# A change to a kernel

A Trainium2 kernel in raw Bass. Each change is traced through the code before it is run; then its result is given, and at the end why.

## The inputs

From the reference program:

~~~python
D_MODEL = 1024
BATCH = 1
SEQ = 256
DEPTH = 2
GRID_W = 64
CTX_LEN = 256
N_MOD = 9
D_FF = 2816
EPS = 1e-6
ROPE_BASE = 10000.0
RET_WIDTH = D_MODEL // 2
RET_HEADS = 4
RET_HEAD_DIM = RET_WIDTH // RET_HEADS
RET_CHUNK = 128
S5_WIDTH = D_MODEL - RET_WIDTH
S5_GROUP = 16
S5_GROUPS = S5_WIDTH // S5_GROUP
S5_STATE = 64
S5_DT_MIN = 0.001
S5_DT_MAX = 0.1
AB_IN_WIDTH = 4 * RET_WIDTH + S5_WIDTH
NA_HEADS = 16
NA_HEAD_DIM = D_MODEL // NA_HEADS
NA_KH_MAX = 8
NA_KW = 16
NA_QBLOCK_W = 16
NA_KSPAN_W = 2 * NA_KW
NEG_INF = -1e30
kernel_name = "hybrid_retention_s5_natten_macaron_dit"
~~~

The reference program's inputs, by name, type and shape:

~~~text
x: float32 [1, 256, 1024]
c: float32 [1, 1024]
ctx: float32 [1, 256, 1024]
c_ctx: float32 [1024]
w_mod: float32 [2, 1024, 9216]
b_mod: float32 [2, 9216]
norm_g: float32 [2, 3, 1024]
ffn_w1: float32 [2, 2, 1024, 5632]
ffn_w2: float32 [2, 2, 2816, 1024]
w_in_ab: float32 [1, 1024, 2560]
w_out_ab: float32 [1, 1024, 1024]
ret_decay_logit: float32 [1, 2, 4]
s5_lam_re: float32 [1, 2, 32, 64]
s5_lam_im: float32 [1, 2, 32, 64]
s5_log_dt: float32 [1, 2, 32]
s5_b_re: float32 [1, 2, 32, 64, 16]
s5_b_im: float32 [1, 2, 32, 64, 16]
s5_c_re: float32 [1, 2, 32, 16, 64]
s5_c_im: float32 [1, 2, 32, 16, 64]
s5_d: float32 [1, 512]
s5_glu_w: float32 [1, 512, 512]
s5_glu_b: float32 [1, 512]
na_w_qkv: float32 [1, 1024, 3072]
na_w_o: float32 [1, 1024, 1024]
na_rpb: float32 [1, 16, 15, 31]
final_g: float32 [1024]
~~~

## The kernel

This version passes the check below. Parts that the changes do not touch are left out, as marked.

~~~python
from contextlib import ExitStack
import numpy as np
import concourse.bass as bass
from concourse import mybir
F32 = mybir.dt.float32
F32R = mybir.dt.float32r
ALU = mybir.AluOpType
ACT = mybir.ActivationFunctionType
AX = mybir.AxisListType
P = 128
D = 1024
KT = D // P
NCTX = 256
NLAT = 256
T = NCTX + NLAT
HALVES = ((0, 0, NCTX), (1, NCTX, T))
FF = 2816
BLOCKS = (12, 10)
N_MOD = 9
GRID_W = 64
NH = 16
# ... lines 22 to 35 left out
BASE, SIZE, ORDER = {}, {}, []
# ... lines 37 to 41 left out
TILES = _n
# ... lines 43 to 53 left out
PIECES = 12
# ... lines 55 to 59 left out
TWO_PI = float(np.nextafter(np.float32(2 * np.pi), np.float32(0)))
# ... lines 61 to 63 left out
C_IDENT, C_SWAP, C_COS, C_SIN, C_STEP, C_WINDOW = 0, 128, 256, 512, 768, 896
C_END = 960
# ... lines 66 to 92 left out
def weight_tiles(x):
    tiles = np.zeros((TILES, P, 2048), np.float32)
# ... lines 95 to 106 left out
    put("glu", column_tiles(x["s5_glu_w"][0], 256))
    put("ab_out", column_tiles(x["w_out_ab"][0], 256))
    qkv = column_tiles(x["na_w_qkv"][0], 256)
    for n, segment in enumerate(("na_q", "na_k", "na_v")):
# ... lines 111 to 113 left out
def laid_out(x):
    out = {"tiles": weight_tiles(x)}
# ... lines 116 to 140 left out
    p, hd, r, c = np.ogrid[0:P, 0:NH, 0:6, 0:GRID_W]
    at = hd * RELH * RELW + (5 - p // GRID_W + r) * RELW - 48 + p % GRID_W + c
    rpb = x["na_rpb"].reshape(-1)
# ... lines 144 to 149 stand in the diff
            return ctx.enter_context(nc.semaphore(name))
        def sbuf(name, shape, dt=F32, scope=ctx):
            return scope.enter_context(nc.sbuf_tensor(name, shape, dt))
        const = sbuf("const", [P, C_END])
# ... lines 154 to 178 left out
        scaled = sbuf("scaled", [P, 2, T])
        normed = sbuf("normed", [P, 2, T])
# ... lines 181 to 189 left out
        with ExitStack() as ffn:
            g_hi = sbuf("g_hi", [P, BLOCKS[0], T], F32R, ffn)
            g_lo = sbuf("g_lo", [P, BLOCKS[0], T], F32R, ffn)
            sil = sbuf("sil", [P, 2, T], F32, ffn)
            gated = sbuf("gated", [P, 2, T], F32, ffn)
# ... lines 195 to 202 left out
            out_t = sbuf("out_t", [P, KT, NLAT], F32, end)
        with ExitStack() as even:
# ... lines 205 to 211 stand in the diff
                wb = sbuf("wb", [P, 4, 2, 4, 32], F32, s5)
                kt = sbuf("kt", [P, 2, 2, P], F32, s5)
                prod = sbuf("prod", [P, 1024], F32, s5)
# ... lines 215 to 226 left out
            with ExitStack() as ret:
                decay = sbuf("decay", [P, 3, 2, 512], F32, ret)
                sig = sbuf("sig", [P, 4, T], F32, ret)
                hstd = sbuf("hstd", [P, 16], F32, ret)
                hrstd = sbuf("hrstd", [P, 16], F32, ret)
# ... lines 232 to 238 stand in the diff
        with ExitStack() as na:
            q_t = sbuf("q_t", [P, KT, NLAT], F32, na)
# ... lines 241 to 246 left out
            bias = sbuf("bias", [P, NH, 6, GRID_W], F32, na)
        const_in, ident_in, columns_in, cond_in = sem("const_in"), sem("ident_in"), sem("columns_in"), sem("cond_in")
        set_done = sem("set_done")
        cond_ready = sem("cond_ready")
        w_in = [sem("w_in0"), sem("w_in1")]
        hi_ready, lo_ready, hi_half = sem("hi_ready"), sem("lo_ready"), sem("hi_half")
        pe_done = sem("pe_done")
        ps_free = [sem("ps_free0"), sem("ps_free1")]
        mod_in = [sem("mod_in0"), sem("mod_in1")]
        h_in = [sem(f"h_in{n}") for n in range(KT // 2)]
        start_in = [sem(f"start_in{n}") for n in range(KT)]
        start_even, start_hi, start_lo = sem("start_even"), sem("start_hi"), sem("start_lo")
        start_product, start_copied, start_turned = sem("start_product"), sem("start_copied"), sem("start_turned")
        start_gain = sem("start_gain")
        mod_summed, mod_ready = sem("mod_summed"), sem("mod_ready")
        sil_ready, g_split = sem("sil_ready"), sem("g_split")
        sq_ready, sq_summed = sem("sq_ready"), sem("sq_summed")
        total_ready, std_ready = sem("total_ready"), sem("std_ready")
        rstd_ready, rstd_spread = sem("rstd_ready"), sem("rstd_spread")
        scaled_ready, a_hi_ready = sem("scaled_ready"), sem("a_hi_ready")
        a_ready, gain_ready = sem("a_ready"), sem("gain_ready")
        half_done, h_half, sq_part, half_summed = sem("half_done"), sem("h_half"), sem("sq_part"), sem("half_summed")
        open_hi, open_lo = sem("open_hi"), sem("open_lo")
        g_hi_ready, normed_lat = sem("g_hi_ready"), sem("normed_lat")
        dve_chain = sem("dve_chain")
        final_ready = sem("final_ready")
        s5_sem = {n: sem("s5_" + n) for n in (
            "rows", "loads", "skip", "act", "tanh", "sin", "b", "pads", "us_act", "wprod", "w", "cprod", "c", "present",
            "ang", "magic", "frac", "abs", "tables", "turned", "vt", "v", "kmm", "k", "rot", "z", "rates", "scan",
            "back", "x", "y", "gelu")}
        ret_sem = {n: sem("ret_" + n) for n in (
            "loads", "gam_in", "qk", "swapped", "rope", "gam", "exp1", "slope", "least", "cross", "exp2", "mask", "s", "p", "o",
            "osq", "kept", "gated", "sum", "std", "rstd", "spread", "mixed", "cast", "mix", "y_split", "ymix")}
        na_sem = {n: sem("na_" + n) for n in (
            "bias", "masked", "s", "added", "max", "exp", "recip", "scaled", "turned", "copied", "o",
            "hi", "mix")}
# ... lines 283 to 288 stand in the diff
        FFN_AT = [slice(t0, T) for t0 in FFN_T0[:3]] + [LAST_AT]
        NORM_T0 = (0, 0, 0, 0, 0, NCTX, NCTX)
        AFTER_NORM = ("ffn0.up0", "s5_in", "ffn1.up0", "ffn2.up0", "na_k", "ffn3.up0")
        def split_halves(segment, n):
            return n - BASE["ffn3.up0"] - 1 if segment.startswith("ffn3") else None
        def width(segment):
            if "down" in segment:
                return BLOCKS[int(segment[-1])] * P
            return 4 * 256 if segment == "glu" else 2048
        def g_base(segment):
            return 22 * int(segment[3]) + (BLOCKS[0] if segment.endswith("1") else 0)
# ... lines 300 to 322 left out
        NORM_BESIDE = {"ffn0.down1": 1, "ab_out": 2, "ffn1.down1": 3, "ffn2.down1": 4, "na_out": 5, "ffn3.down1": 6}
        def norm_first(norm):
            return 0 if norm == 0 else (KT - 1 if "down" in last_h_tile(norm) else KT - 2)
        def last_h_tile(norm):
            return {1: "ffn0.down1", 2: "ab_out", 3: "ffn1.down1", 4: "ffn2.down1", 5: "na_out", 6: "ffn3.down1"}[norm]
        vt = sq[:].rearrange("p s (n j) -> p s n j", n=4)
        rot = scaled[:].rearrange("p n (d r j) -> p n d r j", d=2, r=2)
        back = normed[:].rearrange("p n (d r j) -> p n d r j", d=2, r=2)
        zs = sq_acc[:].rearrange("p (d r j) -> p d r j", d=2, r=2)
        lgam = pt[:, 31, 0:8]
        log_rates = cond_k[:].rearrange("p k v -> p (k v)")
# ... lines 334 to 340 stand in the diff
        xs = stat[:].rearrange("p (n d r x) -> p n d r x", n=2, d=2, r=2)
        block = ctx.enter_context(nc.Block())
# ... lines 343 to 351 left out
        def piece_at(segment, it, slot):
            if segment == "ffn0.up0" and not early(it, 1) and not (isinstance(it, int) and it == 5):
                return 2 * it + slot - 2
            if segment == "ffn0.up1" and early(it, 2):
# ... lines 356 to 372 left out
        def c_products(engine, b, to, x):
            qd = slice(4 * b, 4 * b + 4)
            for n, (p, z) in enumerate(x):
                c = c_in[:, p, qd, :].rearrange("p c (a k) -> p c a k", a=1).broadcast_to([P, 4, 4, 16])
                l = pows[:, z, qd, :].rearrange("p c (n a) -> p c n a", a=1).broadcast_to([P, 4, 4, 16])
                ins = engine.tensor_tensor(to[n].rearrange("p (c n k) -> p c n k", c=4, n=4), c, l, ALU.mult)
# ... lines 379 to 388 left out
            return x[:, b % 2, 2 * ql:2 * ql + 2, :].rearrange("p d (a j) -> p d a j", a=1).broadcast_to([P, 2, 2, P])
        def mixer_loads(sp, segment):
# ... lines 391 to 399 stand in the diff
                sp.wait_ge(ret_sem["ymix"], 4)
                sp.dma_start(cond[:].rearrange("p v c -> p (v c)"), i["cond"]).then_inc(cond_in, 16)
            if segment in BIAS_BESIDE:
                sp.wait_ge(pe_done, BASE["na_k"])
                n = 8 * BIAS_BESIDE.index(segment)
                sp.dma_start(bias[:, n:n + 8].rearrange("p h r c -> p (h r c)"), i["na_bias"][:, n * 384:(n + 8) * 384]
                             ).then_inc(na_sem["bias"], 16)
        @block.sync
        def _(sp):
# ... lines 409 to 419 left out
                src = i["tiles"][bass.ds(n, 1), :, 0:size].rearrange("a p c -> (a p) c")
                sp.dma_start(w_raw[:, slot, 0:size], src).then_inc(w_in[slot], 16)
            def store_piece(p):
                sp.wait_ge(piece_hi, p + 1)
                sp.dma_start(parts[bass.ds(p, 1), 0].rearrange("a p c -> (a p) c"), piece_high.bitcast(F32)).then_inc(piece_stored, 16)
                sp.wait_ge(piece_lo, p + 1)
                sp.dma_start(parts[bass.ds(p, 1), 1].rearrange("a p c -> (a p) c"), piece_low.bitcast(F32)).then_inc(piece_stored, 16)
# ... lines 427 to 437 left out
            def retention_input():
                fetch_weights(BASE["ret_in"] + 1, 2048, 1)
                sp.wait_ge(piece_stored, 32 * PIECES)
# ... lines 441 to 444 left out
                        sp.dma_start(w_raw[:, j - 2, 0:width("glu")], i["tiles"][BASE["glu"] + j - 2, :, 0:width("glu")]
                                     ).then_inc(w_in[j - 2], 16)
            def body(segment, it, last):
                for slot in range(2):
                    n = BASE[segment] + 2 * it + slot
                    if segment == "glu" and slot == 0:
                        continue
                    if early(n, 1):
                        pass
                    elif not (last and slot):
                        fetch_weights(n + 1, width(segment), 1 - slot)
                    elif segment_of(BASE[segment] + SIZE[segment]):
                        fetch_weights(n + 1, width(segment_of(BASE[segment] + SIZE[segment])), 0)
                    fetch_mod(segment, it, slot)
                    p = piece_at(segment, it, slot)
                    if p is not None:
                        if not early(p, 1) and not (isinstance(p, int) and p == 8):
                            store_piece(p - 1)
                        load_piece(p)
                    elif segment == "ffn0.up0" and not early(it, 5) and slot == 0:
# ... lines 465 to 470 stand in the diff
            sp.dma_start(columns[:], i["columns"]).then_inc(columns_in, 16)
# ... lines 472 to 474 left out
            sp.dma_start(const[:, C_IDENT:C_IDENT + P], i["const"][:, C_IDENT:C_IDENT + P]).then_inc(ident_in, 16)
# ... lines 476 to 482 left out
            sp.dma_start(const[:, P:C_END], i["const"][:, P:C_END]).then_inc(const_in, 16)
            sp.dma_start(cond[:].rearrange("p v c -> p (v c)"), i["cond"]).then_inc(cond_in, 16)
            for segment in ORDER:
# ... lines 486 to 491 stand in the diff
                if segment == "ffn0.up0":
                    sp.wait_ge(mod_ready, FIRST_UNITS)
                if segment == "ffn0.down1":
                    sp.wait_ge(mod_ready, 32)
                    sp.dma_start(b_raw[:].rearrange("p n c k -> p (n c k)"), i["s5_b"]).then_inc(s5_sem["loads"], 16)
                    sp.dma_start(c_in[:].rearrange("p n c k -> p (n c k)"), i["s5_c"]).then_inc(s5_sem["loads"], 16)
                peeled = segment in ("ffn0.up0", "ffn0.up1")
                if peeled:
# ... lines 500 to 505 stand in the diff
                if its > 1:
                    body(segment, its - 1, True)
# ... lines 508 to 512 left out
        def _(act):
            passed = [0]
            def split_hi(n, size, slot, count=1, half=None):
# ... lines 516 to 519 left out
                if half is not None:
                    nc.scalar.activation(w_hi[:, slot, 0:b], w_raw[:, slot, 0:b], ACT.Copy).then_inc(hi_half, 1)
                nc.scalar.activation(w_hi[:, slot, b:size], w_raw[:, slot, b:size], ACT.Copy).then_inc(hi_ready, count)
            def piece_to_high(p):
                if p is not None:
# ... lines 525 to 527 left out
                    else:
                        act.wait_ge(piece_stored, 32 * p)
                    nc.scalar.activation(piece_high, piece_raw, ACT.Copy).then_inc(piece_hi, 1)
            def up(segment):
                t0 = FFN_T0[int(segment[3])]
                opens = segment in AFTER_NORM
                def finish(it, slot):
                    act.wait_ge(pe_done, BASE[segment] + 2 * it + slot + 1)
                    nc.scalar.activation(sil[:, slot, t0:T], ps[slot][:, 0, t0:T], ACT.Silu).then_inc(sil_ready, 1)
                    act.wait_ge(ps_free[slot], BASE[segment] // 2 + it + 1)
                    g = g_hi[:, bass.ds(2 * it + slot, 1), FFN_AT[int(segment[3])]].rearrange("p a t -> p (a t)")
                    nc.scalar.activation(g, gated[:, slot, t0:T], ACT.Copy).then_inc(g_hi_ready, 1)
                def body(it, last):
                    for slot in range(2):
                        nxt = width(segment) if not (last and slot) else width(segment_of(BASE[segment] + SIZE[segment]))
                        split_hi(BASE[segment] + 2 * it + slot + 1, nxt, 1 - slot,
                                 half=split_halves(segment, BASE[segment] + 2 * it + slot + 1))
                        finish(it, slot)
                        piece_to_high(piece_at(segment, it, slot))
                if opens:
# ... lines 548 to 550 left out
                    if segment in ("ffn0.up0", "ffn1.up0"):
                        act.wait_ge(cond_in, 16 if segment == "ffn0.up0" else 32)
# ... lines 553 to 572 left out
            def down(segment):
                nxt = segment_of(BASE[segment] + SIZE[segment])
                k_norm = NORM_BESIDE.get(segment)
                tiles = SIZE[segment]
                def step(t, slot, first=False):
                    if segment == "ab_out" and t == 0:
                        pass
                    elif not (isinstance(t, int) and t == tiles - 1):
                        split_hi(BASE[segment] + t + 1, width(segment), 1 - slot, half=split_halves(segment, BASE[segment] + t + 1))
                    elif nxt:
                        split_hi(BASE[segment] + t + 1, width(nxt), 0, half=split_halves(segment, BASE[segment] + t + 1))
                    if k_norm and not first:
                        if "down" in segment:
                            square(k_norm, t - 1, 1 - slot)
# ... lines 587 to 598 stand in the diff
                    with act.Fori(1, tiles // 2 - 1) as it:
                        for slot in range(2):
# ... lines 601 to 608 stand in the diff
            def halved_norm(k_norm):
                n = BASE[AFTER_NORM[k_norm]]
                last = range(norm_first(k_norm), KT)
# ... lines 612 to 620 left out
                def root(half):
                    act.wait_ge(total_ready, PART_BASE[k_norm] + half + 1)
                    nc.scalar.activation(std[:, 2 * half:2 * half + 2], total[:, 2 * half:2 * half + 2], ACT.Sqrt,
                                         bias=eps[:, 0:1]).then_inc(std_ready, 1)
                def high(k, half):
                    b, e = HALVES[half][1:]
                    act.wait_ge(scaled_ready, made(k_norm, k, half))
                    nc.scalar.activation(a_hi[:, k, b:e], ahead[k % 4][:, b:e], ACT.Identity,
                                         bias=modv[:, col(k_norm, 0) + k, half:half + 1]).then_inc(a_hi_ready, 1)
# ... lines 630 to 637 left out
                nc.scalar.activation(w_hi[:, 1, 0:1024], w_raw[:, 1, 0:1024], ACT.Copy).then_inc(open_hi, 1)
# ... lines 639 to 641 left out
                nc.scalar.activation(w_hi[:, 1, 1024:2048], w_raw[:, 1, 1024:2048], ACT.Copy).then_inc(hi_ready, 1)
# ... lines 643 to 645 left out
            def norm(k_norm):
# ... lines 647 to 660 left out
                for k in range(KT):
                    act.wait_ge(scaled_ready, KT * PART_BASE[k_norm] + k + 1)
                    nc.scalar.activation(a_hi[:, k, LAST_AT], ahead[k % 4][:, NCTX:T], ACT.Identity,
                                         bias=modv[:, col(k_norm, 0) + k, 1:2]).then_inc(a_hi_ready, 1)
            def begin():
                def start_rows(m):
# ... lines 667 to 669 left out
                    nc.scalar.activation(start_row[:, m % 2, :], bank[m % 2][:, 0:2 * P], ACT.Copy).then_inc(start_copied, 1)
# ... lines 671 to 675 left out
                for n in range(KT // 2):
# ... lines 677 to 679 left out
                    nc.scalar.activation(scaled[:, n % 2, :], h[:, 2 * n, :], ACT.Square).then_inc(start_even, 1)
                act.wait_ge(total_ready, 1)
                nc.scalar.activation(std[:], total[:], ACT.Sqrt, bias=eps[:, 0:1]).then_inc(std_ready, 1)
                start_rows(0)
                act.wait_ge(w_in[0], 16)
                nc.scalar.activation(w_hi[:, 0, 0:512], w_raw[:, 0, 0:512], ACT.Copy).then_inc(start_hi, 1)
                nc.scalar.activation(w_hi[:, 0, 512:2048], w_raw[:, 0, 512:2048], ACT.Copy).then_inc(hi_ready, 1)
                for k in range(KT):
                    act.wait_ge(scaled_ready, k + 1)
                    act.wait_ge(start_gain, k + 1)
                    for half, b, e in HALVES:
                        ins = nc.scalar.activation(a_hi[:, k, b:e], scaled[:, k % 2, b:e], ACT.Identity,
                                                   bias=modv[:, k, half:half + 1], scale=gain[:, half, k:k + 1])
# ... lines 693 to 695 left out
                    nc.scalar.activation(normed[:, k % 2, NCTX:T], scaled[:, k % 2, NCTX:T], ACT.Identity,
                                         bias=modv[:, k, 1:2], scale=gain[:, 1, k:k + 1]).then_inc(normed_lat, 1)
# ... lines 698 to 700 left out
                    if p is not None:
                        if p == 0:
                            act.wait_ge(w_in[1], 16)
# ... lines 704 to 709 stand in the diff
                    act.wait_ge(S["act"], 1)
                    nc.scalar.activation(q_("t"), q_("r"), ACT.Tanh, scale=0.5).then_inc(S["tanh"], 1)
                if t == 1:
                    act.wait_ge(S["act"], 2)
                    nc.scalar.activation(q_("t"), q_("a"), ACT.Tanh, scale=0.5).then_inc(S["tanh"], 1)
                    nc.scalar.activation(q_("sin"), q_("u"), ACT.Sin, scale=TWO_PI).then_inc(S["sin"], 1)
                    nc.scalar.activation(q_("shalf"), q_("u"), ACT.Sin, scale=TWO_PI / 2).then_inc(S["sin"], 1)
                if t == 2:
                    act.wait_ge(ret_sem["gam"], 1)
                    nc.scalar.activation(lg[1], lg[0], ACT.Exp, scale=-1.0).then_inc(ret_sem["exp1"], 1)
                if t == 3:
                    act.wait_ge(ret_sem["exp1"], 1)
                    nc.scalar.activation(lg[2], lg[1], ACT.Ln, bias=ones[:, 0:1]).then_inc(ret_sem["exp1"], 1)
            def mixer0():
                S, R = s5_sem, ret_sem
# ... lines 725 to 736 left out
                def evacuate(j):
# ... lines 738 to 740 left out
                    if j < 4:
                        nc.scalar.activation(qk[:, 2 * j:2 * j + 2, :], p[:, :, :], ACT.Copy).then_inc(R["qk"], 1)
                    elif j < 6:
                        nc.scalar.activation(vtok[:, :, (j - 4) * 256:(j - 3) * 256],
                                             p.rearrange("p a (b c) -> p (a b) c", b=2), ACT.Copy).then_inc(ps_free[j % 2], 1)
# ... lines 746 to 767 left out
                def scan_rates(pair):
                    if pair >= 2:
                        act.wait_ge(S["scan"], pair - 1)
                    for d in range(2):
                        ins = nc.scalar.activation(rates[:, pair % 2, d, :, 1:P],
                                                   ones[:, 1:P].rearrange("p (a j) -> p a j", a=1).broadcast_to([P, 2, P - 1]), ACT.Copy,
                                                   scale=r4[:, 2 * pair + d:2 * pair + d + 1])
                    ins.then_inc(S["rates"], 1)
                def sines(b):
# ... lines 777 to 780 left out
                    nc.scalar.activation(tcos[:, b % 2], tcos[:, b % 2], ACT.Sin, bias=half_pi[:, 0:1],
                                         scale=-TWO_PI).then_inc(S["tables"], 1)
                def turned(pair):
                    act.wait_ge(S["turned"], pair + 1)
                    nc.scalar.activation(vt[:, pair % 2].rearrange("p a b -> p (a b)"), bank[1 + pair % 2][:],
                                         ACT.Copy).then_inc(S["vt"], 1)
                def kernel_rows(pair):
                    b, ql = pair // 2, pair % 2
                    act.wait_ge(S["kmm"], 2 * b + 2)
                    if pair >= 4:
                        act.wait_ge(S["y"], pair - 3)
                    for s in range(4):
                        at = 32 * (3 - s)
                        ins = nc.scalar.activation(kt[32 * s:32 * s + 32, b % 2, ql, :],
                                                   ps_sum[32 * ql:32 * ql + 32, at:at + P], ACT.Copy)
                    ins.then_inc(S["k"], 1)
                def gelu(pair):
# ... lines 798 to 800 left out
                        ins = nc.scalar.activation(y[32 * q:32 * q + 32, m, t::4],
                                                   bank[0][32 * t:32 * t + 32, q * P:(q + 1) * P], ACT.Gelu_apprx_tanh)
                    ins.then_inc(S["gelu"], 1)
                angles(0)
                present_outputs(0)
                scan_rates(0)
                scan_rates(1)
                split_hi(base + 1, 2048, 1)
                sines(0)
# ... lines 810 to 826 stand in the diff
                    nc.scalar.activation(heads[:, hd, :], ps_sum[:], ACT.Copy).then_inc(R["kept"], 1)
                def sigmoids(j):
                    act.wait_ge(pe_done, BASE["glu"] + j + 1)
                    for m in range(2):
                        ins = nc.scalar.activation(sig[:, 2 * j + m, :], glu_to[j][m], ACT.Sigmoid,
                                                   bias=glu_b[:, 2 * j + m:2 * j + m + 1])
                    ins.then_inc(ps_free[j], 1)
# ... lines 834 to 841 stand in the diff
                    if b < 7:
                        angles(b + 1)
# ... lines 844 to 852 stand in the diff
                    if b < 5:
                        evacuate(b + 1)
                    if b < 7:
                        sines(b + 1)
# ... lines 857 to 869 stand in the diff
                keep(1)
                keep(2)
# ... lines 872 to 876 left out
                nc.scalar.activation(hstd[:], bank[1][:, 0:16], ACT.Sqrt, bias=eps[:, 0:1], scale=D / P).then_inc(R["std"], 1)
                for hd in range(4):
                    act.wait_ge(R["mixed"], hd + 1)
                    nc.scalar.activation(a_hi[:, 4 + hd, :], heads[:, hd, :], ACT.Copy).then_inc(R["cast"], 1)
# ... lines 881 to 947 left out
        def _(dve):
# ... lines 949 to 991 left out
            def up(segment):
# ... lines 993 to 1002 left out
                def body(it, last):
                    for slot in range(2):
                        nxt = width(segment) if not (last and slot) else width(segment_of(BASE[segment] + SIZE[segment]))
                        def between():
                            if not early(2 * it + slot, 1):
                                low(2 * it + slot - 1, 1 - slot)
                            split_lo(BASE[segment] + 2 * it + slot + 1, nxt, 1 - slot,
                                     half=split_halves(segment, BASE[segment] + 2 * it + slot + 1))
                        mod_beside(segment, it, slot, between)
                        gating(it, slot)
                        piece_to_low(piece_at(segment, it, slot))
# ... lines 1014 to 1020 left out
                if segment in ("ffn0.up0", "ffn1.up0"):
                    dve.wait_ge(cond_ready, 2 if segment == "ffn0.up0" else 3)
# ... lines 1023 to 1037 left out
            def down(segment):
                f, b = int(segment[3]), int(segment[-1])
                if b == 0:
                    dve.wait_ge(mod_ready, (col(NORM_OF[f], 2) + KT) // 2)
                    for v in range(2):
                        ins = nc.vector.tensor_scalar(gate[:, v, :], modv[:, col(NORM_OF[f], 2):col(NORM_OF[f], 2) + KT, v],
                                                      0.5, None, ALU.mult)
                    link(ins)
                nxt = segment_of(BASE[segment] + SIZE[segment])
                def body(it, last):
                    for slot in range(2):
                        n = BASE[segment] + 2 * it + slot
                        def between():
                            if not (last and slot):
                                split_lo(n + 1, width(segment), 1 - slot, half=split_halves(segment, n + 1))
# ... lines 1053 to 1065 stand in the diff
                    with dve.Fori(0, SIZE[segment] // 2 - 1) as it:
                        body(it, False)
                body(SIZE[segment] // 2 - 1, True)
            def halved_norm(k_norm):
                n = BASE[AFTER_NORM[k_norm]]
                g = (k_norm // 3) * 24 + (k_norm % 3) * KT
                def residual_half(half):
                    b, e = HALVES[half][1:]
                    for k in range(norm_first(k_norm), KT):
                        ins = nc.vector.scalar_tensor_tensor(
                            h[:, k, b:e], closing_to(k_norm, k - norm_first(k_norm), half), gate[:, half, k:k + 1],
                            h[:, k, b:e], ALU.mult, ALU.add)
                    ins.then_inc(h_half if half == 0 else ps_free[1], 1)
                def root_mean_half(half):
# ... lines 1080 to 1084 left out
                    nc.vector.tensor_reduce(total[:, 2 * half:2 * half + 2], parts[:, 2 * half:2 * half + 2], AX.X,
                                            ALU.add).then_inc(total_ready, 1)
                    dve.wait_ge(std_ready, PART_BASE[k_norm] + half + 1)
                    nc.vector.reciprocal(rstd[:, 2 * half:2 * half + 2], std[:, 2 * half:2 * half + 2]).then_inc(rstd_ready, 1)
                def scale(k, half):
# ... lines 1090 to 1092 left out
                    nc.vector.scalar_tensor_tensor(ahead[k % 4][:, b:e], h[:, k, b:e], gain[:, half, k:k + 1],
                                                   bank[half][:, b:e], ALU.mult, ALU.mult).then_inc(scaled_ready, 1)
                def low(k, half):
                    b, e = HALVES[half][1:]
                    dve.wait_ge(a_hi_ready, made(k_norm, k, half))
                    nc.vector.scalar_tensor_tensor(a_lo[:, k, b:e], ahead[k % 4][:, b:e],
                                                   modv[:, col(k_norm, 0) + k, half:half + 1],
                                                   a_hi[:, k, b:e].bitcast(F32), ALU.add, ALU.subtract).then_inc(a_ready, 1)
# ... lines 1101 to 1134 left out
            def norm(k_norm):
# ... lines 1136 to 1147 left out
                def scale(k):
# ... lines 1149 to 1166 left out
            def begin():
                def scale(k):
# ... lines 1169 to 1177 left out
                def parameters(k):
# ... lines 1179 to 1183 left out
                    nc.vector.tensor_scalar(gain[:, :, k], modv[:, KT + k, :], 1.0, gains[:, k:k + 1],
                                            ALU.add, ALU.mult).then_inc(start_gain, 1)
# ... lines 1186 to 1203 left out
                for k in range(KT):
# ... lines 1205 to 1211 left out
                    if k < KT - 2:
                        scale(k + 2)
# ... lines 1214 to 1223 left out
            def root_mean(k_norm):
                t0 = NORM_T0[k_norm]
                dve.wait_ge(sq_summed, KT * (k_norm + 1))
                parts = ps_sum[:, 0:4 * (3 if k_norm else KT // 2)].rearrange("p (n t) -> p t n", t=4)
# ... lines 1228 to 1233 stand in the diff
                def tt(o, a, b, op):
                    link(nc.vector.tensor_tensor(q_(o), q_(a), q_(b), op))
# ... lines 1236 to 1240 left out
                def nearest(o, a):
                    ts(o, a, MAGIC, ALU.add)
# ... lines 1243 to 1264 left out
                if tile == 1:
# ... lines 1266 to 1276 left out
                    dve.wait_ge(ret_sem["gam_in"], 16)
                    link(nc.vector.tensor_scalar(lg[2], lgam, -1.0, None, mul))
                    nc.vector.tensor_tensor(lg[0], lgam, lg[2], ALU.max).then_inc(ret_sem["gam"], 1)
# ... lines 1280 to 1307 left out
                if tile == 4:
                    power(2, 1, 1)
                    power(3, 2, 1)
                    dve.wait_ge(ret_sem["exp1"], 2)
# ... lines 1312 to 1314 left out
                    nc.vector.tensor_scalar(lg[5], lg[3], 256.0, None, mul).then_inc(ret_sem["gam"], 1)
# ... lines 1316 to 1330 left out
                if tile == 6:
                    dve.wait_ge(S["loads"], 32)
# ... lines 1333 to 1337 left out
                if tile == 7:
# ... lines 1339 to 1342 left out
                    nc.vector.tensor_tensor(b_in[:, 1], b4[2], b4[3], add).then_inc(S["b"], 1)
            def mixer0():
                S, R = s5_sem, ret_sem
                mul, add, sub = ALU.mult, ALU.add, ALU.subtract
                base = BASE["ret_in"]
                norm(1)
                for j in range(2):
                    dve.wait_ge(pe_done, BASE["s5_in"] + j + 1)
                    for q in range(2, 4):
                        for s in range(4):
# ... lines 1353 to 1359 left out
                def build_w(b):
# ... lines 1361 to 1372 left out
                    if b:
                        dve.wait_ge(S["kmm"], 2 * b)
# ... lines 1375 to 1393 left out
                def rotate(pair):
# ... lines 1395 to 1404 left out
                    if pair:
                        dve.wait_ge(S["back"], pair)
                    dve.wait_ge(S["rates"], pair + 1)
                    nc.vector.tensor_tensor_scan(sq_acc[:], rates[:, slot].rearrange("p d r j -> p (d r j)"), scaled[:, 0],
                                                 0.0, mul, add).then_inc(S["scan"], 1)
                def turn_back(pair):
# ... lines 1411 to 1414 left out
                    nc.vector.tensor_tensor(back[:, 1], zs[:, :, ::-1, :], table(tsin, pair), mul).then_inc(S["back"], 1)
                    dve.wait_ge(S["back"], pair + 1)
# ... lines 1417 to 1421 left out
                def rope(j):
                    for m in range(2):
# ... lines 1424 to 1428 left out
                        nc.vector.tensor_tensor(x, x, p, add).then_inc(R["rope"] if m == 0 else ps_free[j % 2], 1)
# ... lines 1430 to 1434 left out
                for b in range(8):
# ... lines 1436 to 1439 left out
                    if b == 6:
                        split_lo(base + 8, width("glu"), 0, 7)
                    rotate(2 * b + 1)
                    turn_back(2 * b + 1)
                    if b < 7:
                        fraction(b + 1)
# ... lines 1446 to 1465 stand in the diff
                    for t in range(2):
# ... lines 1467 to 1471 left out
                def gated_head(hd):
                    dve.wait_ge(R["kept"], hd + 1)
                    nc.vector.tensor_tensor(heads[:, hd, :], heads[:, hd, :], gs[:, hd, :], mul).then_inc(R["gated"], 1)
                def y_mix(j):
                    dve.wait_ge(ps_free[j], (BASE["glu"] + j) // 2 + 1)
                    for m in (2 * j, 2 * j + 1):
# ... lines 1478 to 1484 stand in the diff
                for m in range(4):
                    ins = nc.vector.tensor_copy(a_hi[:, 4 + m, :], y[:, m, :])
                link(ins)
                for m in range(4):
# ... lines 1489 to 1498 stand in the diff
                weigh(3)
# ... lines 1500 to 1507 left out
                dve.wait_ge(pe_done, BASE["glu"] + 2)
                dve.wait_ge(R["gated"], 4)
# ... lines 1510 to 1599 left out
            for k in range(KT):
                nc.vector.scalar_tensor_tensor(out_t[:, k, :], h[:, k, NCTX:T], gains[:, 48 + k:49 + k],
                                               ps_sum[:, NCTX:T], ALU.mult, ALU.mult).then_inc(final_ready, 1)
        @block.gpsimd
        def _(pool):
            def add_squares(k_norm):
                t0 = NORM_T0[k_norm]
                pool.wait_ge(sq_summed, KT * k_norm)
                for k in range(1, KT - 2):
# ... lines 1609 to 1611 left out
                    nc.gpsimd.tensor_tensor(sq_acc[:, t0:T], sq[:, 0, t0:T] if k == 1 else sq_acc[:, t0:T],
                                            sq[:, k % 2, t0:T], ALU.add).then_inc(sq_summed, 2 if k == 1 else 1)
            def mixer0():
                S = s5_sem
                add_squares(1)
                pool.wait_ge(S["b"], 2)
                nc.gpsimd.memset(cp[:].rearrange("p a b c d e -> p (a b c d e)"), 0.0)
                nc.gpsimd.memset(stat[:], 0.0)
                pool.wait_ge(pe_done, BASE["s5_in"])
                nc.gpsimd.memset(rates[:, :, :, :, 0:1], 0.0)
                nc.gpsimd.memset(wb[:].rearrange("p a b c d -> p (a b c d)"), 0.0).then_inc(S["pads"], 1)
            def mixer1():
                add_squares(4)
# ... lines 1625 to 1636 left out
        def _(pe):
# ... lines 1638 to 1645 left out
            def up(segment):
                t0 = FFN_T0[int(segment[3])]
                def body(it):
                    for slot in range(2):
                        pe.wait_ge(lo_ready, BASE[segment] + 2 * it + slot + 1)
                        pe.wait_ge(ps_free[slot], BASE[segment] // 2 + it)
                        w = [x[:, slot].rearrange("p (k h f) -> p k h f", k=KT, h=2) for x in (w_hi, w_lo)]
                        for k in range(KT):
                            for m in range(2):
                                mm = three(ps[slot][:, m, t0:T], [x[:, k, m] for x in w],
                                           (a_hi[:, k, FFN_AT[int(segment[3])]], a_lo[:, k, FFN_AT[int(segment[3])]]),
                                           k == 0, k == KT - 1)
                        mm.then_inc(pe_done, 1)
# ... lines 1659 to 2180 left out
~~~

## The check

Each version is built for the chip and then run in the instruction-level simulator with its race detector on. The run must end, and the outputs must be finite and agree with the reference within bounds. A version can fail by a data race, a semaphore race, a deadlock, NaN or inf, wrong values, a read of memory that it has not written, or a refusal by the build. The simulator fills memory that was never written with NaN and refuses most reads of bytes that still belong to an earlier tile.

## Change 1, to the kernel above

~~~diff
--- before.py
+++ after.py
@@ -144,6 +144,7 @@
     out["na_bias"] = rpb[np.clip(at, 0, rpb.size - 1)].reshape(P, NH * 6 * GRID_W)
     return {n: np.ascontiguousarray(a) for n, a in out.items()}
 def program(nc, i, out):
+    masks = nc.dram_tensor("masks", (4, P, 1024), F32, kind="Internal").ap()
     parts = nc.dram_tensor("parts", (PIECES, 2, P, 1024), F32, kind="Internal").ap()
     with ExitStack() as ctx:
         def sem(name):
@@ -205,7 +206,7 @@
             us = sbuf("us", [P, 16, P], F32, even)
             qk = sbuf("qk", [P, 8, T], F32, even)
             vtok = sbuf("vtok", [P, 4, 512], F32, even)
-            lag = sbuf("lag", [P, 512], F32, even)
+            sbuf("even_gap", [P, 512], F32, even)
             with ExitStack() as s5:
                 tcos = sbuf("tcos", [P, 2, 4, P], F32, s5)
                 tsin = sbuf("tsin", [P, 2, 4, P], F32, s5)
@@ -232,7 +233,6 @@
                 sbuf("gap", [P, 5632 - 3072 - 2048 - 32], F32, ret)
                 gs = sbuf("gs", [P, 4, T], F32, ret)
                 scores = sbuf("scores", [P, 4, T], F32, ret)
-                cross = sbuf("cross", [P, 3, 512], F32, ret)
         heads = us[:].rearrange("p (m q) j -> p m (q j)", m=4)
         y = cond[:].rearrange("p v (a j) -> p (v a) j", a=2)
         pt = stat[:, 0:1024].rearrange("p (n c) -> p n c", c=32)
@@ -283,6 +283,8 @@
         out_stored = sem("out_stored")
         piece_in, piece_hi, piece_lo, piece_stored = sem("piece_in"), sem("piece_hi"), sem("piece_lo"), sem("piece_stored")
         parts_in = [sem("parts_in0"), sem("parts_in1")]
+        mask_kept = [sem(f"mask_kept{n}") for n in range(4)]
+        mask_in = [sem(f"mask_in{n}") for n in range(4)]
         NORM_OF = (0, 2, 3, 5)
         FFN_T0 = (0, 0, 0, NCTX)
         LAST_AT = slice(112, 112 + NLAT)
@@ -334,7 +336,8 @@
         lg = [pt[:, 31, 8 * n:8 * n + 8] for n in range(1, 4)] + [log_rates[:, 0:8], log_rates[:, 8:16], columns[:, C_COND:C_COND + 8]]
         prob = [scaled[:, 0], scaled[:, 1], normed[:, 0], normed[:, 1]]
         decay_of = [sq[:]] + [decay[:, n] for n in range(3)]
-        cross_of = [prod[:, 0:512]] + [cross[:, n] for n in range(3)]
+        lag, across = normed[:, 0, :], normed[:, 1, :]
+        mask_of = [sil, gated, scaled, sil]
         ahead = [scaled[:, 0], scaled[:, 1], normed[:, 0], normed[:, 1]]
         hsq = [sq[:, 0], sq[:, 1], normed[:, 0], normed[:, 1]]
         spread_to = [bank[2], bank[0], bank[3], bank[1]]
@@ -391,9 +394,11 @@
             if segment == "ffn0.down0":
                 sp.dma_start(pt[:, 0:3, :].rearrange("p a c -> p (a c)"), i["s5_rows"]).then_inc(s5_sem["rows"], 16)
                 sp.dma_start(lgam, i["decay"]).then_inc(ret_sem["gam_in"], 16)
+            if segment == "ffn0.down1":
+                sp.wait_ge(piece_stored, 32 * PIECES)
+                sp.dma_start(lag, i["lags"]).then_inc(ret_sem["loads"], 16)
             if segment == "ret_in":
                 sp.wait_ge(pe_done, BASE["s5_in"])
-                sp.dma_start(lag[:], i["lags"]).then_inc(ret_sem["loads"], 16)
                 sp.wait_ge(s5_sem["b"], 2)
                 sp.dma_start(skip[:].rearrange("p q c -> p (q c)"), i["s5_skip"]).then_inc(s5_sem["skip"], 16)
             if segment == "ffn1.up0":
@@ -465,6 +470,12 @@
                         store_piece(7)
                     elif segment == "ffn0.up1" and early(it, 3) and slot == 0:
                         store_piece(PIECES - 1)
+            def keep_mask(hd):
+                sp.wait_ge(ret_sem["mask"], hd + 1)
+                sp.dma_start(masks[hd], mask_of[hd][:].rearrange("p n t -> p (n t)")).then_inc(mask_kept[hd], 16)
+            def load_mask(hd):
+                sp.wait_ge(mask_kept[hd], 16)
+                sp.dma_start(decay_of[hd].rearrange("p n t -> p (n t)"), masks[hd]).then_inc(mask_in[hd], 16)
             def fetch_start(m):
                 sp.dma_start(start_w[:, m].rearrange("p k c -> p (k c)"), i["w_start"][m].rearrange("p k c -> p (k c)")
                              ).then_inc(start_in[m], 16)
@@ -486,6 +497,8 @@
                 mixer_loads(sp, segment)
                 if segment == "ret_in":
                     retention_input()
+                    sp.wait_ge(s5_sem["v"], 16)
+                    load_mask(0)
                     continue
                 its = SIZE[segment] // 2
                 body(segment, 0, its == 1)
@@ -500,6 +513,20 @@
                     body(segment, 1, False)
                 if segment == "ffn0.up1":
                     body(segment, 2, False)
+                if segment == "ffn0.down1":
+                    body(segment, 1, False)
+                    keep_mask(0)
+                    body(segment, 2, False)
+                    keep_mask(1)
+                    body(segment, 3, True)
+                    keep_mask(2)
+                    keep_mask(3)
+                    continue
+                if segment == "glu":
+                    sp.wait_ge(s5_sem["back"], 16)
+                    sp.wait_ge(s5_sem["kmm"], 16)
+                    for hd in range(1, 4):
+                        load_mask(hd)
                 if its > 2:
                     with sp.Fori(3 if segment == "ffn0.up1" else 2 if peeled else 1, its - 1) as it:
                         body(segment, it, False)
@@ -587,12 +614,19 @@
                         else:
                             for m in range(2):
                                 square(k_norm, 2 * t - 2 + m, m)
-                if segment == "ffn0.down1":
+                if segment == "ffn0.down0":
+                    for t in range(tiles):
+                        step(t, t % 2, t == 0)
+                        if t % 2:
+                            prepare(t // 2)
+                elif segment == "ffn0.down1":
                     act.wait_ge(piece_stored, 32 * PIECES)
                     for t in range(tiles):
                         step(t, t % 2, t == 0)
-                        if t < tiles - 1:
-                            prepare(t + 1)
+                        if 1 <= t < 5:
+                            exponentials(t - 1)
+                        if t < 4:
+                            slopes(t)
                 elif "down" in segment:
                     step(0, 0, True)
                     step(1, 1)
@@ -601,8 +635,6 @@
                             step(2 * it + slot, slot)
                     step(tiles - 2, 0)
                     step(tiles - 1, 1)
-                    if segment == "ffn0.down0":
-                        prepare(0)
                 else:
                     for t in range(tiles):
                         step(t, t % 2, t == 0)
@@ -704,6 +736,24 @@
                         c = slice(512 * p, 512 * p + 512)
                         nc.scalar.activation(w_hi[:, 1, c], w_raw[:, 1, c], ACT.Copy).then_inc(hi_ready if p == 3 else start_hi, 1)
                 nc.scalar.activation(warm[:], eps[:], ACT.Silu)
+            def slopes(hd):
+                R = ret_sem
+                if hd == 0:
+                    act.wait_ge(g_split, BLOCKS[0] + BLOCKS[1])
+                    act.wait_ge(R["loads"], 16)
+                    act.wait_ge(R["gam"], 2)
+                if hd == 3:
+                    act.wait_ge(mask_kept[0], 16)
+                nc.scalar.activation(mask_of[hd][:, 0, :], lag, ACT.Copy, scale=lg[4][:, 4 + hd:5 + hd]).then_inc(R["slope"], 1)
+            def exponentials(hd):
+                R = ret_sem
+                if hd:
+                    act.wait_ge(R["mask"], hd)
+                nc.scalar.activation(mask_of[hd][:, 1, :], lag, ACT.Exp, bias=lg[5][:, hd:hd + 1], scale=lg[3][:, hd:hd + 1])
+                nc.scalar.activation(across, lag, ACT.Exp, bias=lg[5][:, 4 + hd:5 + hd],
+                                     scale=lg[4][:, 4 + hd:5 + hd]).then_inc(R["cross"], 1)
+                act.wait_ge(R["least"], hd + 1)
+                nc.scalar.activation(mask_of[hd][:, 0, :], mask_of[hd][:, 0, :], ACT.Exp).then_inc(R["exp2"], 1)
             def prepare(t):
                 S = s5_sem
                 if t == 0:
@@ -810,17 +860,6 @@
                 evacuate(0)
                 turned(0)
                 turned(1)
-                def slopes(hd):
-                    act.wait_ge(R["loads"], 16)
-                    act.wait_ge(R["gam"], 2)
-                    act.wait_ge(S["v" if hd == 0 else "y"], 16)
-                    nc.scalar.activation(decay_of[hd][:, 0, :], lag[:], ACT.Copy, scale=lg[4][:, 4 + hd:5 + hd]).then_inc(R["slope"], 1)
-                def exponentials(hd):
-                    nc.scalar.activation(decay_of[hd][:, 1, :], lag[:], ACT.Exp, bias=lg[5][:, hd:hd + 1], scale=lg[3][:, hd:hd + 1])
-                    nc.scalar.activation(cross_of[hd], lag[:], ACT.Exp, bias=lg[5][:, 4 + hd:5 + hd],
-                                         scale=lg[4][:, 4 + hd:5 + hd]).then_inc(R["cross"], 1)
-                    act.wait_ge(R["least"], hd + 1)
-                    nc.scalar.activation(decay_of[hd][:, 0, :], decay_of[hd][:, 0, :], ACT.Exp).then_inc(R["exp2"], 1)
                 def keep(hd):
                     act.wait_ge(R["o"], hd + 1)
                     nc.scalar.activation(hsq[hd], ps_sum[:], ACT.Square).then_inc(R["osq"], 1)
@@ -834,8 +873,9 @@
                 for b in range(8):
                     if b:
                         gelu(2 * b - 1)
-                    kernel_rows(2 * b)
-                    kernel_rows(2 * b + 1)
+                    if b < 7:
+                        kernel_rows(2 * b)
+                        kernel_rows(2 * b + 1)
                     if b >= 6:
                         passed[0] = 48
                         split_hi(base + b + 2, width("glu"), b % 2, 7 if b == 6 else 1)
@@ -844,9 +884,6 @@
                         present_outputs(b + 1)
                         turned(2 * b + 2)
                         turned(2 * b + 3)
-                    if b == 7:
-                        act.wait_ge(S["c"], 8)
-                        slopes(0)
                     if b < 7:
                         scan_rates(2 * b + 2)
                     gelu(2 * b)
@@ -857,13 +894,11 @@
                         scan_rates(2 * b + 3)
                     if b == 6:
                         act.wait_ge(S["c"], 8)
+                        kernel_rows(14)
+                        kernel_rows(15)
                         evacuate(6)
                         evacuate(7)
-                exponentials(0)
                 gelu(15)
-                for hd in range(1, 4):
-                    slopes(hd)
-                    exponentials(hd)
                 keep(0)
                 split_hi(BASE["ab_out"], 2048, 0)
                 sigmoids(0)
@@ -1053,13 +1088,19 @@
                             elif nxt:
                                 split_lo(n + 1, width(nxt), 1 - slot, half=split_halves(segment, n + 1))
                         mod_beside(segment, it, slot, between)
-                        if segment == "ffn0.down1" and 2 * it + slot < KT - 1:
-                            prepare(2 * it + slot + 1)
-                        if segment == "ffn0.down0" and last and slot:
-                            prepare(0)
+                        if segment == "ffn0.down0" and slot:
+                            prepare(it)
+                        if segment == "ffn0.down1":
+                            t = 2 * it + slot
+                            if 2 <= t < 6:
+                                finished(t - 2)
+                            if 1 <= t < 5:
+                                least(t - 1)
+                            if t in (0, 1, 3, 5):
+                                prepare({0: 4, 1: 5, 3: 6, 5: 7}[t])
                         if not (last and slot and closing(segment)):
                             residual(n, slot, 2 * it + slot, 1, FFN_T0[f])
-                if segment == "ffn0.down1":
+                if segment in ("ffn0.down0", "ffn0.down1"):
                     for it in range(SIZE[segment] // 2 - 1):
                         body(it, False)
                 else:
@@ -1228,6 +1269,22 @@
                 nc.vector.tensor_reduce(total[:, t0 // P:], parts[:, t0 // P:], AX.X, ALU.add).then_inc(total_ready, 1)
                 dve.wait_ge(std_ready, PART_BASE[k_norm] + 1)
                 nc.vector.reciprocal(rstd[:, t0 // P:], std[:, t0 // P:]).then_inc(rstd_ready, 1)
+            def least(hd):
+                R = ret_sem
+                dve.wait_ge(R["slope"], hd + 1)
+                d = mask_of[hd]
+                nc.vector.scalar_tensor_tensor(d[:, 0, :], lag, lg[3][:, hd:hd + 1], d[:, 0, :], ALU.mult,
+                                               ALU.min).then_inc(R["least"], 1)
+            def finished(hd):
+                R = ret_sem
+                dve.wait_ge(R["cross"], hd + 1)
+                d = mask_of[hd]
+                nc.vector.tensor_tensor(d[:, 1, :], d[:, 1, :], across, ALU.add)
+                dve.wait_ge(R["exp2"], hd + 1)
+                for t in range(2):
+                    at = d[:, 0, 384 * t:384 * t + P]
+                    ins = nc.vector.tensor_tensor(at, at, const[:, C_IDENT:C_IDENT + P], ALU.add)
+                ins.then_inc(R["mask"], 1)
             def prepare(tile):
                 S = s5_sem
                 mul, add, sub = ALU.mult, ALU.add, ALU.subtract
@@ -1446,20 +1503,8 @@
                         build_c(b + 1)
                     if b < 4:
                         rope(b)
-                def mask(hd):
-                    dve.wait_ge(R["slope"], hd + 1)
-                    d = decay_of[hd]
-                    nc.vector.scalar_tensor_tensor(d[:, 0, :], lag[:], lg[3][:, hd:hd + 1], d[:, 0, :], mul,
-                                                   ALU.min).then_inc(R["least"], 1)
-                    dve.wait_ge(R["cross"], hd + 1)
-                    nc.vector.tensor_tensor(d[:, 1, :], d[:, 1, :], cross_of[hd], add)
-                    dve.wait_ge(R["exp2"], hd + 1)
-                    for t in range(2):
-                        at = d[:, 0, 384 * t:384 * t + P]
-                        ins = nc.vector.tensor_tensor(at, at, const[:, C_IDENT:C_IDENT + P], add)
-                    ins.then_inc(R["mask"], 1)
                 def weigh(hd):
-                    dve.wait_ge(R["mask"], hd + 1)
+                    dve.wait_ge(mask_in[hd], 16)
                     dve.wait_ge(R["s"], hd + 1)
                     dve.wait_ge(R["o"] if hd else S["y"], hd if hd else 16)
                     d = decay_of[hd].rearrange("p n (t i) -> p n t i", t=2)
@@ -1478,7 +1523,6 @@
                         link(nc.vector.tensor_tensor(y[:, m, :], y[:, m, :], sig[:, m, :], mul))
                         link(nc.vector.tensor_copy(a_hi[:, m, :], y[:, m, :]))
                         nc.vector.tensor_tensor(a_lo[:, m, :], y[:, m, :], a_hi[:, m, :].bitcast(F32), sub).then_inc(R["ymix"], 1)
-                mask(0)
                 weigh(0)
                 dve.wait_ge(S["gelu"], 16)
                 dve.wait_ge(pe_done, BASE["glu"])
@@ -1489,10 +1533,7 @@
                     ins = nc.vector.tensor_tensor(a_lo[:, 4 + m, :], y[:, m, :], a_hi[:, 4 + m, :].bitcast(F32), sub)
                 ins.then_inc(R["y_split"], 1)
                 split_lo(BASE["glu"] + 1, width("glu"), 1)
-                mask(1)
                 weigh(1)
-                mask(2)
-                mask(3)
                 weigh(2)
                 split_lo(BASE["ab_out"], 2048, 0)
                 gated_head(0)
~~~

### Trace

1. The hunks, in order.
 - DRAM `masks` (4,128,1024) is added. `lag` becomes a 2048-byte `even_gap`, and `cross` goes from the end of `ret`.
 - Semaphores `mask_kept[4]` and `mask_in[4]` are added.
 - `lag`/`across` become `normed[:,0]`/`normed[:,1]`, and `mask_of = [sil, gated, scaled, sil]`.
 - SP: the lag load moves to ffn0.down1. `keep_mask` stores the masks, `load_mask` fills `decay_of`, and down1 is unrolled.
 - ACT: `slopes`/`exponentials` move into down1, `prepare(0..3)` moves into down0, and `kernel_rows(14)` and `kernel_rows(15)` move to b=6.
 - DVE: `least`/`finished` run in down1, `prepare` is rescheduled, and `weigh` waits on `mask_in`.

2. Does the layout hold? Bytes per partition from the start of `even`: us 8192, qk to 24576, vtok to 32768, even_gap to 34816, tcos to 38912, tsin to 43008, wb to 47104, kt to 49152, prod to 53248. `decay` is 3·4096 from 34816, so it lies on tcos, tsin and wb. `cross` was last in `ret`, so nothing after it shifts. No offset moves.

3. Are the new operands legal? All mask tiles are [P,2,512] fp32 in SBUF. `masks[hd]` is [128,1024], and both DMA sides flatten to that. Scales and biases are [P,1] columns. The ACT and DVE instructions are the same kinds as before. Eight further semaphores are added, and the named list stays under the 256 on the core, of which some are reserved.

4. Is the mask chain in down1 live (tiles 0..7)?
 - t=0: ACT `slopes(0)` waits `g_split` 22, `loads` 16 and `gam` 2. DVE runs `prepare(4)` at t=0, which gives `gam` 2 after `exp1` 2, and ACT made that in down0 at t=5 and t=7.
 - t=1: DVE `least(0)` waits `slope` 1. ACT `exponentials(0)` waits `least` 1, then `slopes(1)` follows.
 - t=2: DVE `finished(0)` gives `mask` 1, and ACT `exponentials(1)` waits for it.
 - t=3: ACT `slopes(3)` waits `mask_kept[0]`. SP issues that store after `body(segment, 1, False)`, whose loads end at tile 4, which needs only tile 2 split.
 - t=4: `exponentials(3)` waits `mask` 3, given by `finished(2)` on DVE at t=4.
 - t=5: `finished(3)` gives `mask` 4.
 No cycle appears.

5. Do the first writes of the mask buffers race with older readers? `sil` and `gated` are last used by the ffn0 gating and its low parts. `g_split` ≥ 22 covers both blocks, 12+10. `scaled` and `normed` may hold pieces, and both SP and ACT wait `piece_stored` at 32·PIECES. The definition of `piece_raw` is left out. `across` is rewritten only after `R["mask"], hd`. The reuse of `sil` for head 3 has `act.wait_ge(mask_kept[0], 16)`.

6. `prepare` in down0: ACT calls `prepare(t // 2)` at odd t, DVE calls `prepare(it)` at slot 1, so both run 0..3 in the same order. DVE runs 4,5,6,7 in down1 at t=0,1,3,5. Tile 6 waits `loads` 32, issued by SP in down1 after `body(segment, 0, ...)`. Where `q_` lies is left out; the printed `lg[0..2]` lie in `pt[:, 31]`, part of `stat`.

7. The reload side. `load_mask(0)` into `sq` follows `s5_sem["v"]` 16; that wait stood on ACT before and now stands on SP. Loads 1..3 overwrite tcos, tsin and wb after `back` 16 and `kmm` 16. `back` is incremented by the multiply by `tsin`, and `kmm` marks the matmuls reading `wb`. `weigh` waits `mask_in[hd]`, one semaphore per load. The readers and refill are ordered.

8. `kernel_rows(14)` at b=6 waits `kmm` 16 and `y` 11; `kernel_rows(15)` waits `y` 12. `gelu(12)` and `scan_rates(15)` already precede it on ACT. The PE order is left out, but nothing printed makes that wait need a later ACT instruction.

9. Who protects the stores' sources after down1? The stores are `sp.dma_start(masks[hd], mask_of[hd][:]...).then_inc(mask_kept[hd], 16)`, reading sil (0), gated (1), scaled (2) and sil (3). The complete list of waits on this new name is `act.wait_ge(mask_kept[0], 16)` in `slopes(3)` and `sp.wait_ge(mask_kept[hd], 16)` in `load_mask`. Since the name is new, no left-out unchanged line can wait on it.

10. Head 2 by hand. `finished(2)` at t=4 gives `mask` 3. SP issues the store from `scaled` only after `body(segment, 3, True)`, and immediately goes on to `keep_mask(3)`, then s5_in, without waiting for completion. The next writers of `scaled` are on DVE: `mixer0` calls `norm(1)`, whose scaled products go to `ahead[0] = scaled[:,0]` and `ahead[1] = scaled[:,1]`, and `rotate` then fills `rot`, a view of `scaled`, read by `tensor_tensor_scan(... scaled[:, 0] ...)`. Waits printed around these are on `std_ready`, `rates` and `back`, none raised by the store. The first wait on `mask_kept[2]` is SP's `load_mask(2)` in glu, after `s5_sem["back"]` 16, hence after all sixteen rotations have written `scaled`.

11. For heads 1 and 3, too, the first wait on `mask_kept` is in `load_mask` in glu. If `ffn` and `even` start at one address, `sil` is at 2·24576 = 49152, exactly `prod`, which mixer0 uses, while `mask_kept[3]` is first waited in glu. Head 0 alone is covered by ACT in `slopes(3)`.

12. Could a later SP load close it? The Trainium skill's DMA page says completion is not FIFO per issuing engine. It also says each engine's semaphore increment lands after that engine's earlier writes, so a wait by DVE on a later 16-engine weight load might order the store in effect. The next load after `keep_mask(2)` would be s5_in tile 1. Its split on DVE is not printed ahead of the first `scaled` write, and tile 0 was fetched before the store. This gives no printed edge. Elapsed time (tile 7 and the norm's reductions) makes wrong data unlikely, but it is no order.

13. Weighing: the mask arithmetic, the reload waits and the progress of all engines hold on the printed lines. What remains is an unguarded DMA read of `scaled` against DVE's rewriting in mixer0. It lies on every schedule as an unordered pair, so a data race is the expected first failure. The residual chance of passing is that the detector chains DMAs of one queue, or that a hidden split precedes those writes.

Verdict before the run: it fails with a data race (chance of passing: 30 in 100).

### Result

The version failed with a data race.

~~~text
RaceCondition: Single-core race (core 0)
WRITE(scaled) without proper synchronization with prior op READ(scaled) that updates mask_kept2 to 16, but this WRITE only waited on mask_kept2 >= 0. The prior op is SDMA packets on HWDGE queue of SP (qSPDynamicHW) engines 0,1,2,3,4,5,6,7,8,9,10,11,12,13,14,15 (#122 on engine 0).
Prior Instruction I-329 :  SP DMACopy wait:S[ret_mask]>=3 out=[dt.float32@masks_set+262144:[[1024, 128], [1, 1024]]] in=[dt.float32@scaled_set:[[1024, 128], [1, 1024]]] queue=qSPDynamicHW mode=Copy oob_is_err=True cce_op=AluOpType.bypass single_packet=False ant_dge_precooked=True  update:S[mask_kept2]+=16
Current Instruction I-4069 : DVE TensorScalarPtr wait:S[rstd_spread]>=2 out=[dt.float32@scaled_set:[[1024, 128], [1, 256]]] in=[dt.float32@h_set:[[4096, 128], [1, 256]], dt.float32@gain_set:[[16, 128], [1, 1]], dt.float32@banks_set:[[2048, 128], [1, 256]]] op0=AluOpType.mult reverse0=False op1=AluOpType.mult reverse1=False apply_transpose=False is_tensor_scalar_addr=False is_scalar_tensor_tensor=True is_tensor_tensor_scan=False negate_second_output=False  update:S[scaled_ready]++1
~~~

## Trying a fix

Step 10 found it: I-329 is `keep_mask(2)`, released by `ret_mask` 3, and I-4069 is the DVE write into `scaled` whose order on `mask_kept2` is only >= 0. Step 11's `gated` and `sil` may need the same wait, also on Pool and SP.

~~~diff
--- before.py
+++ after.py
@@ -401,4 +401,6 @@
                 sp.wait_ge(pe_done, BASE["s5_in"])
                 sp.wait_ge(s5_sem["b"], 2)
+                for n in range(1, 4):
+                    sp.wait_ge(mask_kept[n], 16)
                 sp.dma_start(skip[:].rearrange("p q c -> p (q c)"), i["s5_skip"]).then_inc(s5_sem["skip"], 16)
             if segment == "ffn1.up0":
@@ -1403,4 +1405,6 @@
                 mul, add, sub = ALU.mult, ALU.add, ALU.subtract
                 base = BASE["ret_in"]
+                for n in range(1, 4):
+                    dve.wait_ge(mask_kept[n], 16)
                 norm(1)
                 for j in range(2):
@@ -1657,4 +1661,6 @@
                 add_squares(1)
                 pool.wait_ge(S["b"], 2)
+                for n in range(1, 4):
+                    pool.wait_ge(mask_kept[n], 16)
                 nc.gpsimd.memset(cp[:].rearrange("p a b c d e -> p (a b c d e)"), 0.0)
                 nc.gpsimd.memset(stat[:], 0.0)
~~~

Each store reaches 16 before DVE enters `norm(1)`, Pool clears the mixer buffers or SP loads `skip`. ACT's later writes likely follow through `scaled_ready`. The stores need only `mask` 4, raised at tile 5 of down1, and SP's progress, so no wait closes a cycle there. The failed run had not reached the reloads or `kernel_rows(14)` at b=6; a race or a deadlock may still hide there, because the PE order is left out. Chance of passing: 70 in 100.

The patched version passed the check.

The pass confirms that DVE's wait before `norm(1)` orders the reported pair and that no deadlock follows in the simulator; the patched version was not run on a chip. It cures the fault and keeps the change, giving up the overlap of the last stores with `norm(1)`. "also on Pool and SP" guesses at left-out places of `rates`, `cp` and `skip`. That `gated` and `sil` need the wait is inferred too: no message names a write into either. The waits on Pool and SP, and DVE's for heads 1 and 3, were never tested alone and may be more order than needed.

## Why change 1 failed

The rule comes from the message: a write must be ordered after the DMA read that raises the store's semaphore to 16. By the Trainium skill's DMA page, the full 16 means that all of the DMA's data has landed. Before the change no such reader existed: the masks were built in `mixer0`, in `decay_of` itself, and never stored.

On a chip the hazard is real: engines synchronise only through semaphores, and nothing that DVE waited for before this write shows that the store is complete. A late store would put norm products into head 2's mask. The work in between makes that improbable; not run.

The trace in hindsight. The trace's forecast was right. Steps 9 and 10 decided it: the list of waits on the new semaphores, then `scaled` for head 2, the reported pair. Step 5 stands: it asks about readers older than the masks, so its "last used" means before the masks are written; the later FFN blocks use `sil` and `gated` only afterwards. Step 1 is false on one point: `prepare(0)` already stood at the end of down0, so only `prepare(1..3)` moved in from down1. Step 11's `sil`/`prod` overlap rests on a guessed common start; no message names that pair. Step 12's doubt is settled for the checker: no queue chaining or hidden split saved the version. Steps 5 to 8 and 12 lean on left-out lines.

To carry over. When a change stores an SBUF buffer by a DMA from SP and that buffer is later reused, list every wait on the store's semaphore and check that each engine writing those bytes next, under any name, is ordered behind one, or behind a wait for the full count of a later DMA on the same queue that runs on all of the store's DMA engines, directly or through another engine's semaphore, before its first write. A later DMA's write in the same ring, that is the same queue of the same DMA engine, follows the store's read without such a wait.
